# A change to a kernel

A Trainium2 kernel in Tile for eight cores. Each change is traced through the code before it is run; then its result is given, and at the end why.

## The inputs

From the reference program:

~~~python
D_MODEL = 1024
BATCH = 1
SEQ = 256
DEPTH = 2
D_MIX = D_MODEL
D_RG = D_MIX // 2
RG_BLOCKS = 8
RG_BLOCK_W = D_RG // RG_BLOCKS
CONV_W = 4
RG_C = 8.0
GLA_HEADS = 4
GLA_VD = D_MIX - D_RG
GLA_KD = GLA_VD // 2
GLA_DK = GLA_KD // GLA_HEADS
GLA_DV = GLA_VD // GLA_HEADS
GLA_RANK = 16
GLA_TAU = 16.0
GLA_CHUNK = 64
D_IN = 2 * D_RG + 2 * GLA_KD + 2 * GLA_VD + GLA_RANK
D_FF = 2816
N_EXPERTS = 8
TOP_K = 2
N_DENSE = (DEPTH + 1) // 2
N_MOE = DEPTH // 2
EPS = 1e-6
kernel_name = "hybrid_rglru_gla_moe_adaln_trunk"
_drawn_inputs = setup_float32
def setup_float32(seed: int = 0) -> dict:
    key = jax.random.key(0)
    ks = jax.random.split(key, 32)
    def nrm(k, shape, scale):
        return scale * jax.random.normal(k, shape, jnp.float32)
    a0 = jax.random.uniform(ks[13], (DEPTH, D_RG), jnp.float32, 0.9, 0.999)
    a_root = a0 ** (1.0 / RG_C)
    rg_lambda = jnp.log(a_root) - jnp.log1p(-a_root)
    return {
        "x": nrm(ks[0], (BATCH, SEQ, D_MODEL), 1.0),
        "c": nrm(ks[1], (BATCH, D_MODEL), 1.0),
        "ada_w": nrm(ks[2], (DEPTH, D_MODEL, 6 * D_MODEL), 0.5 * D_MODEL ** -0.5),
        "ada_b": nrm(ks[3], (DEPTH, 6 * D_MODEL), 0.01),
        "norm_mix_g": 1.0 + nrm(ks[4], (DEPTH, D_MODEL), 0.05),
        "norm_ffn_g": 1.0 + nrm(ks[5], (DEPTH, D_MODEL), 0.05),
        "w_in": nrm(ks[6], (DEPTH, D_MODEL, D_IN), D_MODEL ** -0.5),
        "rg_conv_w": nrm(ks[7], (DEPTH, CONV_W, D_RG), CONV_W ** -0.5),
        "rg_conv_b": nrm(ks[8], (DEPTH, D_RG), 0.01),
        "rg_wa": nrm(ks[9], (DEPTH, RG_BLOCKS, RG_BLOCK_W, RG_BLOCK_W), RG_BLOCK_W ** -0.5),
        "rg_ba": nrm(ks[10], (DEPTH, D_RG), 0.01),
        "rg_wx": nrm(ks[11], (DEPTH, RG_BLOCKS, RG_BLOCK_W, RG_BLOCK_W), RG_BLOCK_W ** -0.5),
        "rg_bx": nrm(ks[12], (DEPTH, D_RG), 0.01),
        "rg_lambda": rg_lambda,
        "gla_wg2": nrm(ks[14], (DEPTH, GLA_RANK, GLA_KD), GLA_RANK ** -0.5),
        "gla_bg": nrm(ks[15], (DEPTH, GLA_KD), 0.1),
        "gla_norm_g": 1.0 + nrm(ks[16], (DEPTH, GLA_DV), 0.05),
        "w_out": nrm(ks[17], (DEPTH, D_MIX, D_MODEL), D_MIX ** -0.5),
        "ffn_w1": nrm(ks[18], (N_DENSE, D_MODEL, D_FF), D_MODEL ** -0.5),
        "ffn_w3": nrm(ks[19], (N_DENSE, D_MODEL, D_FF), D_MODEL ** -0.5),
        "ffn_w2": nrm(ks[20], (N_DENSE, D_FF, D_MODEL), D_FF ** -0.5),
        "router_w": nrm(ks[21], (N_MOE, D_MODEL, N_EXPERTS), D_MODEL ** -0.5),
        "moe_w1": nrm(ks[22], (N_MOE, N_EXPERTS, D_MODEL, D_FF), D_MODEL ** -0.5),
        "moe_w3": nrm(ks[23], (N_MOE, N_EXPERTS, D_MODEL, D_FF), D_MODEL ** -0.5),
        "moe_w2": nrm(ks[24], (N_MOE, N_EXPERTS, D_FF, D_MODEL), D_FF ** -0.5),
        "final_g": 1.0 + nrm(ks[25], (D_MODEL,), 0.05),
    }
def setup_float32(seed=0):
    import zlib
    import numpy as np
    out = dict(_drawn_inputs(seed))
    spreads = {}
    factors = {'rg_conv_b': 4.403, 'rg_ba': 64.0, 'rg_bx': 44.518, 'gla_bg': 3.915, 'gla_norm_g': 3.926}
    for name, (base, spread) in spreads.items():
        noise = np.random.default_rng([zlib.crc32(name.encode()), seed]).standard_normal(out[name].shape)
        drawn = base * np.exp(spread * noise) if base else spread * noise
        out[name] = __import__('jax').numpy.asarray(drawn.astype(out[name].dtype))
    for name, factor in factors.items():
        out[name] = (out[name] * factor).astype(out[name].dtype)
    return out
def setup_inputs():
    return {k: jnp.asarray(v).astype(jnp.bfloat16) for k, v in setup_float32(0).items()}
~~~

## The kernel

This version passes the check below. Parts that the changes do not touch are left out, as marked.

~~~python
import ml_dtypes
import numpy as np
from concourse import mybir
import concourse.bass as bass
BF = mybir.dt.bfloat16
F32 = mybir.dt.float32
I32 = mybir.dt.int32
U8 = mybir.dt.uint8
ACT = mybir.ActivationFunctionType
ALU = mybir.AluOpType
AX = mybir.AxisListType
G8 = [list(range(8))]
ALL = ("core_a", "core_b", "hbm")
# ... lines 14 to 19 stand in the diff
        "ada_w": (None, ALL, None),
        "rg_conv_w": (None, None, ALL),
        "rg_conv_b": (None, ALL),
        "rg_wa": (None, ALL, None, None),
        "rg_ba": (None, ALL),
        "rg_wx": (None, ALL, None, None),
        "rg_bx": (None, ALL),
        "rg_lambda": (None, ALL),
        "gla_wg2": (None, None, ("core_a", "core_b")),
        "gla_bg": (None, ("core_a", "core_b")),
        "gla_norm_g": (None, "hbm"),
# ... lines 31 to 39 stand in the diff
    out = outs[0]
    V, S, T, P, SP = nc.vector, nc.scalar, nc.tensor, nc.gpsimd, nc.sync
    DATA = mybir.DependencyReason.DATA
    def after(i, j, cls=mybir.DependencyClass.NoSync):
        tc.add_manual_dep(i.ins, j.ins.name, mybir.DependencyInfo(cls, DATA), reason="order")
    def table(i):
        S.add_instruction(mybir.InstLoadActFuncSet(
            act_func_set_id=i, name=nc.get_next_instruction_name(), engine=mybir.EngineType.Activation))
    def act(o, i, func, **k):
        return S.activation(o, i, func, **k)
# ... lines 50 to 52 left out
    table(SET_LN_EXP)
    bulk = []
    hold = []
    def load(o, i, ahead=3):
        d_ = SP.dma_start(out=o, in_=i)
        if len(bulk) >= ahead:
            after(d_, bulk[-ahead], mybir.DependencyClass.Sync)
        while hold:
            after(d_, hold.pop(), mybir.DependencyClass.Sync)
        bulk.append(d_)
    jj, ii = np.meshgrid(np.arange(128), np.arange(128), indexing="ij")
    tri = (jj < ii).astype(np.float32)
    iota = np.repeat(np.arange(256, dtype=np.float32)[None, :], 128, axis=0)
# ... lines 66 to 75 stand in the diff
    colc[:64, 1], colc[64:, 1] = 1.5957691216057308, 1.0
    colc[:64, 2], colc[64:, 2] = 1.5957691216057308 * 0.044715, 0.0
    colc[:, 3] = np.float32(1.0 + 2.0 ** -23)
    idc = nc.inline_tensor(np.concatenate([np.eye(128, dtype=np.float32), colc], axis=1), "ident_cols_c")
    pid = SP.partition_id()
    head = pid // 2
    with (
        tc.sbuf_pool(name="cst", bufs=1) as cst,
        tc.sbuf_pool(name="wts", bufs=1) as wts,
        tc.sbuf_pool(name="act", bufs=1) as acp,
        tc.sbuf_pool(name="rot", bufs=2) as rot,
        tc.psum_pool(name="pers", bufs=1) as pers,
        tc.psum_pool(name="ps", bufs=4) as psp,
    ):
        def psf():
            return psp.tile([128, 512], F32, tag="ps", name="psf")
        def psb():
            return psp.tile([128, 1024], BF, tag="ps", name="psb")
        bank = [pers.tile([128, 512], F32, name=f"bank{i}") for i in range(4)]
        cT = cst.tile([128, 1], BF, name="cT")
        SP.dma_start(out=cT[:], in_=ins["c"].rearrange("o p -> p o"))
        xt = acp.tile([128, 2, 1024], BF, tag="E0", name="xt")
        SP.dma_start(out=xt[:, 0, :], in_=ins["x"][0, 0:128, :])
        adaw = [[None] * 3 for _ in range(2)]
        for l in range(2):
            for q in range(3):
                adaw[l][q] = wts.tile([128, 2048], BF, tag=f"A{l}{q}", name=f"adaw{l}{q}")
        idcol = cst.tile([128, 136], F32, name="idcol")
        idf, col = idcol[:, 0:128], idcol[:, 128:136]
        AB = cst.tile([96, 128], BF, name="AB")
        SP.dma_start(out=adaw[0][0][:], in_=ins["ada_w"][0, :, 0:2048])
        SP.dma_start(out=xt[:, 1, :], in_=ins["x"][0, 128:256, :])
        NR = cst.tile([40, 128], BF, name="NR")
        VR = cst.tile([32, 128], BF, name="VR")
        WMt = cst.tile([64, 2, 192], BF, name="WM")
        WM = [WMt[:, l] for l in range(2)]
        wg2t = cst.tile([16, 2, 64], BF, name="wg2")
        wg2 = [wg2t[:, l] for l in range(2)]
        mask = cst.tile([128, 384], U8, name="mask")
        rw = cst.tile([128, 8, 8], BF, name="rw")
        ti = cst.tile([128, 384], BF, name="ti")
        trib, iotab = ti[:, 0:128], ti[:, 128:384]
        xo = acp.tile([32, 1024], BF, tag="rc0", name="xo")
        V.memset(VR[:], 0.0)
        SP.dma_start(out=VR[6:14, 0:64], in_=ins["rg_conv_w"].rearrange("l t c -> (l t) c"))
        SP.dma_start(out=VR[0:2, 0:64], in_=ins["rg_lambda"][:, :])
        SP.dma_start(out=VR[4:6, 0:64], in_=ins["rg_conv_b"][:, :])
        SP.dma_start(out=NR[0:16, :], in_=ins["norm_mix_g"].rearrange("l (k p) -> (l k) p", p=128))
        def small_loads_a():
            P.dma_start(out=idcol[:], in_=idc[:, :])
            P.dma_start(out=AB[:], in_=ins["ada_b"].rearrange("l (j p) -> (l j) p", p=128))
            P.dma_start(out=VR[2:4, 0:64], in_=ins["rg_bx"][:, :])
            P.dma_start(out=VR[2:4, 64:128], in_=ins["rg_ba"][:, :])
            P.dma_start(out=VR[14:16, 0:64], in_=ins["gla_bg"][:, :])
            P.dma_start(out=VR[16:18, 64:128], in_=ins["gla_norm_g"][:, :])
            P.dma_start(out=WMt[:, :, 0:64], in_=ins["rg_wx"][:, 0].rearrange("l p e -> p l e"))
            P.dma_start(out=WMt[:, :, 64:128], in_=ins["rg_wa"][:, 0].rearrange("l p e -> p l e"))
            P.dma_start(out=wg2t[:], in_=ins["gla_wg2"].rearrange("l p c -> p l c"))
        def small_loads_c():
            P.dma_start(out=mask[:], in_=mskc[:, :])
            P.dma_start(out=ti[:], in_=tic[:, :])
            P.dma_start(out=NR[16:32, :], in_=ins["norm_ffn_g"].rearrange("l (k p) -> (l k) p", p=128))
            P.dma_start(out=NR[32:40, :], in_=ins["final_g"].rearrange("(k p) -> k p", p=128))
            P.dma_start(out=rw[:], in_=ins["router_w"][0].rearrange("(k p) e -> p k e", p=128))
        win, wout, wfr = [None] * 2, [None] * 2, [None] * 2
        def load_win(l):
            w = wts.tile([128, 8, 512], BF, tag=f"win{l}", name=f"win{l}")
            wf = cst.tile([128, 8, 16], BF, name=f"wf{l}")
            win[l], wfr[l] = w, wf
            src = ins["w_in"][l].rearrange("(k p) c -> p k c", p=128)
# ... lines 146 to 154 left out
            return [lambda: load(wf[:], src[:, :, 2560:2576])] + [
                lambda o=o, c0=c0, n=n: load(w[:, :, o:o + n], src[:, :, bass.ds(c0, n)]) for o, c0, n in cols]
        def load_wout(l):
            wo = wts.tile([128, 1024], BF, tag=f"wout{l}", name=f"wout{l}")
            wout[l] = wo
            return [lambda: load(wo[0:64, :], ins["w_out"][l, bass.ds(pid * 64, 64), :]),
                    lambda: load(wo[64:128, :], ins["w_out"][l, bass.ds(512 + pid * 64, 64), :])]
        for f_ in load_win(0):
            f_()
        SP.dma_start(out=xo[:], in_=ins["x"][0, bass.ds(pid * 32, 32), :])
        for q in (1, 2):
            load(adaw[0][q][:], ins["ada_w"][0, :, q * 2048:(q + 1) * 2048])
        for f_ in load_wout(0):
            f_()
        w1s = wts.tile([128, 2816], BF, tag="F1", name="w1s")
        w3s = wts.tile([128, 2816], BF, tag="F3", name="w3s")
        w2s = wts.tile([128, 3072], BF, tag="F2", name="w2s")
        w1v, w3v = (t[:].rearrange("p (k c) -> p k c", k=8) for t in (w1s, w3s))
        w2v = w2s[:].rearrange("p (m c) -> p m c", m=3)
        load(w1v, ins["ffn_w1"][0].rearrange("(k p) c -> p k c", p=128))
        load(w3v, ins["ffn_w3"][0].rearrange("(k p) c -> p k c", p=128))
# ... lines 176 to 182 stand in the diff
        todo += w1_ + load_wout(1) + [
            lambda: load(ohs[:], ohc[bass.ds(pid, 1), :, :].rearrange("o p e -> (o p) e"))]
        def loads(n, dep):
            hold.append(dep)
# ... lines 187 to 215 stand in the diff
        ones = cst.tile([128, 128], BF, name="ones")
        rx = acp.tile([64, 260], BF, name="rx")
        sT = acp.tile([128, 384], BF, name="sT")
        La = acp.tile([64, 256], F32, name="La")
        cs = cst.tile([128, 4], F32, name="cs")
        cact = cst.tile([128, 1], BF, name="cact")
        epst = cst.tile([128, 1], F32, name="epst")[:]
        mods = [cst.tile([128, 48], F32, name=f"mod{l}") for l in range(2)]
        Am = [cst.tile([128, 8], F32, name=f"Am{l}") for l in range(2)]
        Af = [cst.tile([128, 8], F32, name=f"Af{l}") for l in range(2)]
        ng = cst.tile([128, 72], F32, name="ng")
# ... lines 227 to 234 left out
        def mod_tiles(n, tag):
            mp = cst.tile([128, n], F32, name=f"mp{tag}")
            mr = cst.tile([128, 8, 48], F32, tag="mr", name=f"mr{tag}")
            return mp[:], mr[:].rearrange("p r f -> p (r f)")[:, 0:8 * n].rearrange("p (r f) -> p r f", r=8)
        def mod_mm(l, q0, q1, mp):
            n = (q1 - q0) * 16
            pm = psf()
            T.matmul(pm[:, 0:n], AB[:], id8[:, l * 48 + q0 * 16:l * 48 + q1 * 16], start=True, stop=False, skip_group_check=True)
            for q in range(q0, q1):
                for j in range(16):
                    cidx = (q - q0) * 16 + j
                    T.matmul(pm[:, cidx:cidx + 1], adaw[l][q][:, j * 128:(j + 1) * 128], cact[:], start=False, stop=True, skip_group_check=True)
            V.tensor_copy(mp, pm[:, 0:n])
        def mod_sum(l, q0, q1, mv):
            V.tensor_reduce(mods[l][:, q0 * 16:q1 * 16], mv.rearrange("p r f -> p f r"), AX.X, ALU.add)
        def mkA(dst, l, m, goff):
            V.scalar_tensor_tensor(dst[:], mods[l][:, m * 8:(m + 1) * 8], 1.0, ng[:, goff:goff + 8], ALU.add, ALU.mult)
        fold = {}
        def fold_f(l, part=None):
            if part in (None, 0):
                pw = psb()
                for k in range(8):
                    T.transpose(pw[0:16, k * 128:(k + 1) * 128], wfr[l][:, k, :], idb[:])
                fold[l] = acp.tile([16, 1024], BF, tag="rc1", name="wft")
                act(fold[l][:], pw[0:16, :], ACT.Copy)
            if part in (None, 1):
                pf = psf()
                for k in range(8):
                    T.matmul(pf[:, k * 64:(k + 1) * 64], fold[l][:, k * 128:(k + 1) * 128], wg2[l], start=True, stop=True)
                act(win[l][:, :, 0:64], pf[:].rearrange("p (k c) -> p k c", k=8), ACT.Copy)
        WT, bri, cneg = [], [], []
        sp_ = {}
        def small_a(l):
            V.tensor_copy(WM[l][:, 128:192], idf[0:64, 0:64])
            wt = cst.tile([64, 4, 192], BF, name=f"WT{l}")
            for t in range(4):
                V.tensor_scalar(wt[:, t, :], WM[l], vt[0:64, 6 + l * 4 + t:7 + l * 4 + t], None, ALU.mult)
            WT.append(wt)
            cbb = cst.tile([64, 1], BF, name=f"cbb{l}")
            V.tensor_copy(cbb[:], vt[0:64, 4 + l:5 + l])
            sp_[l] = cbb
        def small_b(l):
            cbb = sp_[l]
            y = cst.tile([64, 6], F32, name=f"sp{l}")
# ... lines 279 to 281 left out
            pb = psf()
            T.matmul(pb[:, 0:1], WM[l][:, 0:128], cbb[:], start=True, stop=True)
            b = cst.tile([128, 1], F32, name=f"bri{l}")
            V.tensor_tensor(b[:], pb[:, 0:1], vt[:, 2 + l:3 + l], ALU.add)
            bri.append(b)
            V.tensor_scalar(y[:, 3:4], vt[0:64, l:l + 1], -1.0, 0.0, ALU.mult, ALU.max)
            V.tensor_tensor(y[:, 4:5], y[:, 3:4], y[:, 2:3], ALU.add)
            cn = cst.tile([64, 2], F32, name=f"cneg{l}")
            V.tensor_scalar(cn[:, 0:1], y[:, 4:5], -8.0, None, ALU.mult)
            V.tensor_scalar(cn[:, 1:2], y[:, 4:5], -16.0, None, ALU.mult)
            cneg.append(cn)
        def warm(n, rhs=None, o=None):
            rhs = ti[:] if rhs is None else rhs
            pw_ = psf() if o is None else o
            for _ in range(n):
                T.matmul(pw_[:, 0:rhs.shape[1]], ones[:], rhs, start=True, stop=True)
        xn = acp.tile([128, 2, 1024], BF, tag="E1", name="xn")
        ssx = cst.tile([128, 8], F32, name="ssx")
# ... lines 300 to 305 left out
        V.memset(ones[:], 1.0)
        V.memset(rx[:], 0.0)
        for i in range(4):
            V.memset(bank[i][:, 256:512], 0.0)
        P.memset(La[:], 0.0)
        V.tensor_scalar(cs[:, 3:4], cT[:], -40.0, None, ALU.max)
        act(cs[:, 0:1], cs[:, 3:4], ACT.Exp, scale=-1.0)
        V.tensor_scalar(cs[:, 1:2], cs[:, 0:1], 1.0, None, ALU.add)
        V.reciprocal(cs[:, 2:3], cs[:, 1:2])
        V.tensor_mul(cact[:], cs[:, 2:3], cs[:, 3:4])
        V.tensor_copy(idb[:], idf)
        V.tensor_scalar(id8[:], idf[0:96, 0:96], 0.125, None, ALU.mult)
        def norm_x(i):
            if i == 0:
                V.scalar_tensor_tensor(xn[:, i, :], xt[:, i, :], 1.0, xt[:, i, :], ALU.mult, ALU.mult, accum_out=ssx[:, i:i + 1])
# ... lines 321 to 324 left out
        def scale_x(i):
            V.tensor_scalar(xn[:, i, :], xt[:, i, :], ssx[:, 4 + i:5 + i], None, ALU.mult)
        pks = [psb(), psb()]
        def turn_x(i):
            for k in range(8):
                T.transpose(pks[k // 4][:, (k % 4) * 256 + i * 128:(k % 4) * 256 + (i + 1) * 128], xn[:, i, k * 128:(k + 1) * 128], idb[:])
        warm(12, rhs=sT[:], o=bank[0])
# ... lines 332 to 335 left out
        with tc.collective(replica_groups=G8, shared_outs=[mv], sems=1) as cc:
# ... lines 337 to 339 left out
            pt2 = psb()
            T.transpose(pt2[:, 0:32], VR[:, :], idb[0:32, 0:32])
            T.transpose(pt2[:, 32:48], NR[0:16, :], idb[0:16, 0:16])
# ... lines 343 to 351 left out
            warm(3, rhs=sT[:], o=bank[0])
# ... lines 353 to 355 left out
        for k in (0, 4, 1, 5, 2, 3, 6, 7):
            src = pks[k // 4][:, (k % 4) * 256:(k % 4 + 1) * 256]
            if k in (0, 1, 2, 3, 7):
                V.tensor_scalar(hT[k], src, Am[0][:, k:k + 1], mods[0][:, k:k + 1], ALU.mult, ALU.add)
            else:
                act(hT[k], src, ACT.Identity, bias=mods[0][:, k:k + 1], scale=Am[0][:, k:k + 1])
        small_b(0)
        def late():
            po = psb()
            for k in range(8):
                T.transpose(po[:, k * 32:(k + 1) * 32], xo[:, k * 128:(k + 1) * 128], idb[0:32, 0:32])
            V.tensor_copy(xT[:].rearrange("p k t -> p (k t)"), po[:, 0:256])
            pt = psb()
            T.transpose(pt[:, 0:40], NR[:, :], idb[0:40, 0:40])
            V.tensor_copy(ng[:, 16:40], pt[:, 16:40])
        def b3(ap, n):
            return ap.unsqueeze(2).to_broadcast([ap.shape[0], ap.shape[1], n])
        def t256(tag, p=128, dt=F32):
            return acp.tile([128, 256 if dt == F32 else 512], dt, tag=tag, name=tag)
        def mixer(l, rhs, tok, between=None):
            w = win[l]
            z1, z3, z2, zv = bank
# ... lines 378 to 385 left out
            V.tensor_scalar(t2, z1[0:64, 0:256], bg, 0.0, ALU.add, ALU.min)
# ... lines 387 to 389 left out
            xc, gq = t256("m7"), t256("m8")
            V.tensor_tensor_scan(bs, t2, t1, 0.0, ALU.add, ALU.subtract)
# ... lines 392 to 394 left out
            P.tensor_scalar(gq[:], gq[:], col[:, 2:3], col[:, 1:2], ALU.mult, ALU.add)
            P.tensor_tensor(gq[:], gq[:], xc[:], ALU.mult)
            pri, pu = psf(), psf()
# ... lines 398 to 409 left out
            V.tensor_tensor(d.rearrange("p (c t) -> p c t", t=64), bs4, bs4[:, :, 31:32].to_broadcast([64, 4, 64]), ALU.subtract)
# ... lines 411 to 413 left out
            V.tensor_scalar(sx[:], pri[:, 0:256], bri[l][:], -40.0, ALU.add, ALU.max)
            C = acp.tile([64, 4, 4], F32, name="C")
            V.tensor_tensor(C[:], bs4[:, :, 31:32].to_broadcast([64, 4, 4]), bs4[:, :, 31].unsqueeze(1).to_broadcast([64, 4, 4]), ALU.subtract)
# ... lines 417 to 429 left out
            V.tensor_tensor(kl[:].rearrange("p c t -> p (c t)"), z2[64:128, 0:256], e2, ALU.mult)
            V.scalar_tensor_tensor(ql[:], z2[0:64, 0:256], 0.125, e1, ALU.mult, ALU.mult)
            kk = [None]
            for m, n in ((1, 2), (2, 2), (3, 4)):
                t_ = acp.tile([64, n, 64], BF, name=f"kk{m}")
                V.tensor_tensor(t_[:], kl[:, 0:n, :], C[:, m, 0:n].unsqueeze(2).to_broadcast([64, n, 64]), ALU.mult)
                kk.append(t_)
# ... lines 437 to 444 left out
            pss = psf()
# ... lines 446 to 452 left out
            if tok is None:
                pv = psb()
                for i in range(2):
                    T.transpose(pv[:, i * 128:(i + 1) * 128], vf[:, i * 128:(i + 1) * 128], idb[:])
# ... lines 457 to 460 left out
            V.scalar_tensor_tensor(y, La[:], 0.5, sx[0:64, :], ALU.mult, ALU.subtract)
            act(y, y, ACT.Exp)
            V.scalar_tensor_tensor(gq[:], gq[:], vt[:, 16 + l:17 + l], xc[:], ALU.mult, ALU.mult)
            oT = psf()
# ... lines 465 to 470 left out
            pn = psf()
            T.matmul(pn[:, 0:256], ones[:], osq[:], start=True, stop=True)
            V.scalar_tensor_tensor(y, pu[0:64, 0:256], vt[0:64, 4 + l:5 + l], y, ALU.add, ALU.mult)
            V.tensor_tensor(gq[64:128, :], oT[0:64, 0:256], gq[64:128, :], ALU.mult)
            hh = t256("m3")[0:64, :]
            V.tensor_tensor_scan(hh, a, y, 0.0, ALU.mult, ALU.add)
            rs = t256("m4")[64:128, :]
            act(rs, pn[64:128, 0:256], ACT.Ln, bias=epst[64:128, :], scale=1.0 / 128)
            act(rs, rs, ACT.Exp, scale=-0.5)
            mix = acp.tile([128, 256], BF, name="mix")
            V.tensor_tensor(mix[0:64, :], hh, gq[0:64, :], ALU.mult)
            V.tensor_tensor(mix[64:128, :], gq[64:128, :], rs, ALU.mult)
            warm(5, rhs=ti[:])
            return mix
        class Reduce:
            def __init__(self, extra=None):
                self.extra = extra
                self.snd = [rot.tile([128, 8, 4, 32], BF, name="snd") for _ in range(2)]
# ... lines 489 to 496 left out
            def put(self, g, pt_, perm=False):
                h, o = g // 2, (g % 2) * 2
                dst = self.snd[h][:, :, o:o + 2, :].rearrange("p s k t -> p k s t")
                src = pt_[:, 0:512].rearrange("p (k s t) -> p k s t", k=2, s=8)
                if g % 2 == 0:
                    V.tensor_copy(dst, src)
                else:
                    self.last = act(dst, src, ACT.Copy)
# ... lines 505 to 508 left out
            def finish(self, nwarm=0):
# ... lines 510 to 516 left out
                for h in range(2):
                    pr = psf()
                    for r in range(8):
                        T.matmul(pr[:, 0:128], idb[:], self.rcv[h][:, r, :], start=r == 0, stop=r == 7)
                    self.prs[h] = pr
        sent = []
        def residual(rd, gt, h):
            k4 = slice(h * 4, h * 4 + 4)
            tm = rot.tile([128, 4, 32], F32, name="tm")
            V.tensor_tensor(tm[:], rd.prs[h][:, 0:128].rearrange("p (k t) -> p k t", k=4), b3(gt[:, k4], 32), ALU.mult)
            V.tensor_tensor(xT[:, k4, :], xT[:, k4, :], tm[:], ALU.add)
        def resid_norm(rd, gt, A, nwarm=0):
            xs = acp.tile([128, 8, 32], BF, name="xs")
            xa = acp.tile([128, 8, 32], F32, name="xa")
            pn = psf()
            for h in range(2):
                k4 = slice(h * 4, h * 4 + 4)
                residual(rd, gt, h)
                act(xs[:, k4, :], xT[:, k4, :], ACT.Square)
                V.tensor_tensor(xa[:, k4, :], xT[:, k4, :], b3(A[:, k4], 32), ALU.mult)
            for k in range(8):
                T.matmul(pn[:, 0:32], ones[:], xs[:, k, :], start=k == 0, stop=k == 7)
            rs = rot.tile([128, 32], F32, name="rsn")
            act(rs[:], pn[:, 0:32], ACT.Ln, bias=epst, scale=1.0 / 1024)
            act(rs[:], rs[:], ACT.Exp, scale=-0.5)
            if nwarm:
                warm(nwarm)
            return xa, rs
        def mul_rs(dst, xa, rs, h):
            k4 = slice(h * 4, h * 4 + 4)
            V.tensor_tensor(dst, xa[:, k4, :], rs[:].unsqueeze(1).to_broadcast([128, 4, 32]), ALU.mult)
        def norm_gather(l, xa, rs, sh, tag, fill=None):
            ev = acp.tile([128, 2, 8, 4, 32], BF, tag=tag, name="ev")
            h = acp.tile([128, 2, 4, 32], BF, tag="hs", name="hsend")
# ... lines 551 to 558 stand in the diff
                if fill is not None:
                    fill()
                for f in range(2):
                    cc.wait_inc(cc.sems[f], inc, acquire=[o[f]])
            return lambda k: ev[:, k // 4, :, k % 4, :]
        def wout_partial(l, mix, rd):
            for g in range(4):
                pt_ = psf()
                for u in range(2):
                    k = g * 2 + u
                    T.matmul(pt_[:, u * 256:(u + 1) * 256], wout[l][:, k * 128:(k + 1) * 128], mix[:], start=True, stop=True)
                rd.put(g, pt_)
# ... lines 571 to 575 left out
        def early():
            late()
            rds.append(Reduce(ex))
# ... lines 579 to 588 left out
        xa, rs = resid_norm(rd, mods[0][:, 16:24], Af[0])
        exc = []
        def next_layer():
            fold_f(1, 0)
            exc.extend(mod_tiles(48, "c"))
            mod_mm(1, 0, 3, exc[0])
            fold_f(1, 1)
# ... lines 596 to 602 stand in the diff
                for k in range(8):
                    T.matmul(pa[0:n, j * 256:(j + 1) * 256], wv[:, k, o:o + n], evk(k), start=k == 0, stop=k == 7)
            ft = rot.tile([128, 256], F32, tag="r1k", name="ft")
            act(ft[0:n, :], pa[0:n, 0:256], ACT.Silu)
            V.tensor_tensor(fa[0:n, m, :], ft[0:n, :], pa[0:n, 256:512], ALU.mult)
        table(SET_LN_EXP)
        rd = Reduce(exc)
        rd.send_extra()
        for g in range(4):
            pt_ = psf()
            for u_ in range(2):
                kk = g * 2 + u_
                for m, n in enumerate((128, 128, 96)):
                    T.matmul(pt_[:, u_ * 256:(u_ + 1) * 256], w2v[0:n, m, kk * 128:(kk + 1) * 128], fa[0:n, m, :], start=m == 0, stop=m == 2)
            rd.put(g, pt_)
            if g % 2:
                rd.send(g // 2)
        loads(2, rd.last)
        rd.finish(5)
        mod_sum(1, 0, 3, exc[1])
        mkA(Am[1], 1, 1, 8)
        mkA(Af[1], 1, 4, 24)
# ... lines 625 to 630 stand in the diff
        P.tensor_copy(rwf[:], rw[:])
        rd = wout_partial(1, mix, rds[0])
        loads(5, rd.last)
        rd.finish(5)
# ... lines 635 to 777 stand in the diff
                rd.put(k // 2, p_)
                if k % 4 == 3:
                    rd.send(k // 4)
        for s_ in range(10):
            if s_ < 8:
                down(s_)
            if 0 <= s_ - 1 < 8:
# ... lines 785 to 790 left out
        pn = psf()
        pfn = psb()
# ... lines 793 to 795 left out
        for h in range(2):
            k4 = slice(h * 4, h * 4 + 4)
            residual(rd, gm, h)
            act(xs[:, k4, :], xT[:, k4, :], ACT.Square)
            V.tensor_tensor(xab[:, k4, :], xT[:, k4, :], b3(fg[:, k4], 32), ALU.mult)
        for k in range(4):
            T.transpose(pfn[0:32, k * 128:(k + 1) * 128], xab[:, k, :], idb[:])
        for k in range(8):
            T.matmul(pn[0:32, 0:1], xs[:, k, :], ones[:, 0:1], start=k == 0, stop=k == 7)
        for k in range(4, 8):
            T.transpose(pfn[0:32, k * 128:(k + 1) * 128], xab[:, k, :], idb[:])
        rs = rot.tile([128, 32], F32, name="rsn")[0:32, 0:1]
        act(rs, pn[0:32, 0:1], ACT.Ln, bias=epst[0:32, :], scale=1.0 / 1024)
        act(rs, rs, ACT.Exp, scale=-0.5)
        with tc.collective(replica_groups=G8, shared_outs=[fe[:, 0], fe[:, 1]], sems=2) as cc:
            for f in range(2):
                fo = acp.tile([32, 512], BF, tag=f"rc{f}", name=f"fo{f}")
                if f == 0:
                    V.tensor_scalar(fo[:], pfn[0:32, 0:512], rs, None, ALU.mult)
                else:
                    act(fo[:], pfn[0:32, 512:1024], ACT.Copy, scale=rs)
# ... lines 817 to 823 left out
~~~

## The check

Each version is built for the chip and then run in the instruction-level simulator with its race detector on. The run must end, and the outputs must be finite and agree with the reference within bounds. A version can fail by a data race, a semaphore race, a deadlock, NaN or inf, wrong values, a read of memory that it has not written, or a refusal by the build. The simulator fills memory that was never written with NaN and refuses most reads of bytes that still belong to an earlier tile. Tile gives a tile its slot at its first write; tiles of one tag take their slots in the order in which the code first writes them, while other ready work may be reordered; a deadlock over slots is found when the kernel is built.

## Change 1, to the kernel above

~~~diff
--- before.py
+++ after.py
@@ -14,6 +14,9 @@
 EPS = 1e-6
 SET_LN_EXP = 6
 SET_SILU = 18
+NE = 4
+FE = 704
+MT = [(o, 128) for o in range(0, 640, 128)] + [(576, 64)]
 def input_shard_spec():
     return {
         "c": (None, ALL),
@@ -31,9 +34,9 @@
         "ffn_w1": (None, None, ALL),
         "ffn_w3": (None, None, ALL),
         "ffn_w2": (None, ALL, None),
-        "moe_w1": (None, ("core_a", "core_b"), None, "hbm"),
-        "moe_w3": (None, ("core_a", "core_b"), None, "hbm"),
-        "moe_w2": (None, ("core_a", "core_b"), "hbm", None),
+        "moe_w1": (None, "core_a", None, ("core_b", "hbm")),
+        "moe_w3": (None, "core_a", None, ("core_b", "hbm")),
+        "moe_w2": (None, "core_a", ("core_b", "hbm"), None),
     }
 def kernel(tc, ins, outs):
     nc = tc.nc
@@ -66,10 +69,10 @@
     tic = nc.inline_tensor(np.concatenate([tri, iota], axis=1).astype(ml_dtypes.bfloat16), "tri_iota_c")
     low = (jj <= ii).astype(np.uint8)
     mskc = nc.inline_tensor(np.concatenate([low, np.ones((128, 128), np.uint8), low], axis=1), "mask_c")
-    oh = np.zeros((8, 128, 16), np.float32)
+    oh = np.zeros((8, 128, NE * 8), np.float32)
     for p in range(8):
-        for e in range(2):
-            oh[p, :, e * 8 + 2 * (p // 2) + e] = 1.0
+        for e in range(NE):
+            oh[p, :, e * 8 + NE * (p // 4) + e] = 1.0
     ohc = nc.inline_tensor(oh, "onehot_c")
     colc = np.zeros((128, 8), np.float32)
     colc[:64, 0], colc[64:, 0] = -8.0, -40.0
@@ -176,7 +179,7 @@
         load(w2v[:, 0:2, :], ins["ffn_w2"][0, 0:256, :].rearrange("(m p) c -> p m c", p=128))
         load(w2v[0:96, 2, :], ins["ffn_w2"][0, 256:352, :])
         load(adaw[1][0][:], ins["ada_w"][1, :, 0:2048])
-        ohs = cst.tile([128, 16], F32, name="ohs")
+        ohs = cst.tile([128, NE * 8], F32, name="ohs")
         w1_ = load_win(1)
         todo = [w1_.pop(0)]
         todo += [lambda q=q: load(adaw[1][q][:], ins["ada_w"][1, :, q * 2048:(q + 1) * 2048]) for q in (1, 2)]
@@ -187,29 +190,41 @@
             for _ in range(min(n, len(todo))):
                 todo.pop(0)()
             hold.clear()
-        mw1 = [[None] * 8 for _ in range(2)]
-        mw3 = [[None] * 8 for _ in range(2)]
-        mw2 = [None] * 22
-        def load_moe13(e, k):
-            for nm, d in (("moe_w1", mw1), ("moe_w3", mw3)):
-                t = wts.tile([128, 1408], BF, name=f"{nm}{e}{k}")
-                d[e][k] = t[:]
-                todo.append(lambda t=t, nm=nm: load(t[:], ins[nm][0, e, k * 128:(k + 1) * 128, :]))
-        for e in range(2):
-            for k in range(8):
-                load_moe13(e, k)
-        def load_moe2(u0, n, tag, width):
-            t = wts.tile([128, width], BF, tag=tag, name=f"mw2_{u0}")
+        mw1 = [[None] * 8 for _ in range(NE)]
+        mw3 = [[None] * 8 for _ in range(NE)]
+        mw2 = [[None] * len(MT) for _ in range(NE)]
+        def load_moe13(e, kp):
+            t = wts.tile([128, 4 * FE], BF, name=f"mw13_{e}{kp}")
+            for i, (nm, d) in enumerate((("moe_w1", mw1), ("moe_w3", mw3))):
+                for u in range(2):
+                    d[e][2 * kp + u] = t[:, (2 * i + u) * FE:(2 * i + u + 1) * FE]
+                src = ins[nm][0, e, kp * 256:(kp + 1) * 256, :].rearrange("(k p) c -> p k c", p=128)
+                dst = t[:, 2 * i * FE:(2 * i + 2) * FE].rearrange("p (k c) -> p k c", k=2)
+                todo.append(lambda dst=dst, src=src: load(dst, src))
+        for e in range(NE):
+            for kp in range(4):
+                load_moe13(e, kp)
+        def load_moe2(parts, tag, width):
+            t = wts.tile([128, width], BF, tag=tag, name=f"mw2_{tag}")
+            n = sum(p_[2] for p_ in parts)
             v = t[:, 0:n * 1024].rearrange("p (m c) -> p m c", c=1024)
-            for i in range(n):
-                mw2[u0 + i] = v[:, i, :]
-            spans = [(max(u0, 11 * e), min(u0 + n, 11 * e + 11), e) for e in range(2)]
+            jobs = []
+            u = 0
+            for e, m0, cnt_ in parts:
+                for i in range(cnt_):
+                    mw2[e][m0 + i] = v[:, u + i, :]
+                full = [m for m in range(m0, m0 + cnt_) if MT[m][1] == 128]
+                if full:
+                    jobs.append((v[:, u:u + len(full)], e, full[0] * 128, len(full), 128))
+                if len(full) < cnt_:
+                    jobs.append((v[64:128, u + cnt_ - 1:u + cnt_], e, 640, 1, 64))
+                    P.memset(v[0:64, u + cnt_ - 1, :], 0.0)
+                u += cnt_
             def go(h):
                 c = slice(h * 256, h * 256 + 256)
-                for a0, a1, e in spans:
-                    if a1 > a0:
-                        src = ins["moe_w2"][0, e, (a0 - 11 * e) * 128:(a1 - 11 * e) * 128, c]
-                        load(v[:, a0 - u0:a1 - u0, c], src.rearrange("(m p) c -> p m c", p=128))
+                for dst, e, r0, n_, w_ in jobs:
+                    src = ins["moe_w2"][0, e, r0:r0 + n_ * w_, c]
+                    load(dst[:, :, c], src.rearrange("(m p) c -> p m c", p=w_), 8)
             return go
         idb = cst.tile([128, 128], BF, name="idb")
         id8 = cst.tile([96, 96], BF, name="id8")
@@ -551,8 +566,9 @@
             o = [ev[:, f].rearrange("p r k t -> p r (k t)") for f in range(2)]
             with tc.collective(replica_groups=G8, shared_outs=o, sems=2) as cc:
                 for f in range(2):
+                    mul_rs(xa[:, f * 4:f * 4 + 4, :], xa, rs, f)
+                for f in range(2):
                     k4 = slice(f * 4, f * 4 + 4)
-                    mul_rs(xa[:, k4, :], xa, rs, f)
                     sent.append(V.tensor_tensor(h[:, f], xa[:, k4, :], b3(sh[:, k4], 32), ALU.add))
                     inc = cc.remote_dma_broadcast_einops(
                         o[f], h[:, f].rearrange("p k t -> p (k t)"), remote_sem=cc.sems[f], repeat="R p f -> S p R f")
@@ -596,7 +612,7 @@
             table(SET_SILU)
         evk = norm_gather(0, xa, rs, mods[0][:, 24:32], "E0", next_layer)
         loads(13, sent[-1])
-        fa = acp.tile([128, 3, 256], BF, name="fa")
+        fa = acp.tile([128, 3, 256], BF, tag="fa", name="fa")
         for m, (o, n) in enumerate(((0, 128), (128, 128), (256, 96))):
             pa = psf()
             for j, wv in enumerate((w1v, w3v)):
@@ -625,6 +641,10 @@
         xa, rs = resid_norm(rd, mods[0][:, 40:48], Am[1])
         evk1 = norm_gather(1, xa, rs, mods[1][:, 0:8], "E1", lambda: warm(10))
         loads(11, sent[-1])
+        goes = [load_moe2([(0, 0, 4)], "win0", 4096), load_moe2([(0, 4, 2)], "A00", 2048)]
+        for i, tag in enumerate(("A01", "A02", "A10", "A11", "A12", "F1", "F3")):
+            goes.append(load_moe2([(1 + i // 3, i % 3 * 2, 2)], tag, {"F": 2816, "A": 2048}[tag[0]]))
+        goes += [load_moe2([(3, 2, 3)], "F2", 3072), load_moe2([(3, 5, 1)], "w2x", 1024)]
         rds = []
         mix = mixer(1, evk1, None, lambda: rds.append(Reduce()))
         rwf = cst.tile([128, 8, 8], F32, name="rwf")
@@ -635,143 +655,157 @@
         xa, rs = resid_norm(rd, mods[1][:, 16:24], Af[1], 4)
         h2b = acp.tile([128, 8, 32], BF, tag="hs", name="h2b")
         pl = psf()
-        pt_ = psb()
+        pth = [psb(), psb()]
         hg = [acp.tile([128, 2, 512 + 8 * f], BF, tag=f"E{2 * f}", name=f"hg{f}") for f in range(2)]
         pay = [acp.tile([32, 512 + 8 * f], BF, tag=f"rc{f}", name=f"pay{f}") for f in range(2)]
         lg = acp.tile([32, 64], F32, name="lg")
         with tc.collective(replica_groups=G8, shared_outs=[t[:] for t in hg], sems=2) as cc:
             for f in range(2):
+                mul_rs(xa[:, f * 4:f * 4 + 4, :], xa, rs, f)
+            for f in range(2):
                 k4 = slice(f * 4, f * 4 + 4)
-                mul_rs(xa[:, k4, :], xa, rs, f)
                 V.tensor_tensor(xa[:, k4, :], xa[:, k4, :], b3(mods[1][:, 24 + f * 4:28 + f * 4], 32), ALU.add)
-            P.tensor_copy(h2b[:, 0:4, :], xa[:, 0:4, :])
-            act(h2b[:, 4:8, :], xa[:, 4:8, :], ACT.Copy)
-            for k in range(4):
-                T.matmul(pl[0:32, 0:8], xa[:, k, :], rwf[:, k, :], start=k == 0, stop=False)
-            for k in range(4, 8):
-                T.matmul(pl[0:32, 0:8], xa[:, k, :], rwf[:, k, :], start=False, stop=k == 7)
-            for k in range(4):
-                T.transpose(pt_[0:32, k * 128:(k + 1) * 128], h2b[:, k, :], idb[:])
-            for k in range(4, 8):
-                T.transpose(pt_[0:32, k * 128:(k + 1) * 128], h2b[:, k, :], idb[:])
+                act(h2b[:, k4, :], xa[:, k4, :], ACT.Copy)
+                for k in range(f * 4, f * 4 + 4):
+                    T.matmul(pl[0:32, 0:8], xa[:, k, :], rwf[:, k, :], start=k == 0, stop=k == 7)
+            for k in range(8):
+                T.transpose(pth[k // 4][0:32, (k % 4) * 128:(k % 4 + 1) * 128], h2b[:, k, :], idb[:])
             V.max(lg[:, 8:16], pl[0:32, 0:8])
             V.tensor_scalar(lg[:, 16:17], lg[:, 8:9], -1.0, None, ALU.mult)
-            act(pay[0][:], pt_[0:32, 0:512], ACT.Copy)
             act(lg[:, 24:32], pl[0:32, 0:8], ACT.Exp, bias=lg[:, 16:17])
+            act(pay[0][:], pth[0][0:32, 0:512], ACT.Copy)
             inc = [cc.remote_dma_broadcast_einops(
                 hg[0][:], pay[0][:], remote_sem=cc.sems[0], repeat="R (a j) f -> S (R a) j f", sizes={"j": 2})]
-            V.tensor_copy(pay[1][:, 0:512], pt_[0:32, 512:1024])
+            table(SET_SILU)
             V.scalar_tensor_tensor(lg[:, 32:40], pl[0:32, 0:8], lg[:, 9:10], lg[:, 24:32], ALU.is_ge, ALU.mult, accum_out=lg[:, 18:19])
+            V.tensor_copy(pay[1][:, 0:512], pth[1][0:32, 0:512])
             V.reciprocal(lg[:, 19:20], lg[:, 18:19])
             i_pay = V.tensor_scalar(pay[1][:, 512:520], lg[:, 32:40], lg[:, 19:20], None, ALU.mult)
-            table(SET_SILU)
             inc.append(cc.remote_dma_broadcast_einops(
                 hg[1][:], pay[1][:], remote_sem=cc.sems[1], repeat="R (a j) f -> S (R a) j f", sizes={"j": 2}))
             warm(8)
             for f in range(2):
                 cc.wait_inc(cc.sems[f], inc[f], acquire=[hg[f][:]])
-        gs = acp.tile([128, 2, 2, 8], F32, name="gs")
-        i_gs = V.tensor_tensor(gs[:], hg[1][:, :, 512:520].unsqueeze(2).to_broadcast([128, 2, 2, 8]),
-                               ohs[:].rearrange("p (e f) -> p e f", e=2).unsqueeze(1).to_broadcast([128, 2, 2, 8]), ALU.mult)
+        gs = acp.tile([128, 2, NE, 8], F32, name="gs")
+        for j in range(2):
+            V.tensor_tensor(gs[:, j], hg[1][:, j, 512:520].unsqueeze(1).to_broadcast([128, NE, 8]),
+                            ohs[:].rearrange("p (e f) -> p e f", e=NE), ALU.mult)
         loads(99, i_pay)
-        goes = [load_moe2(0, 4, "win0", 4096)]
-        for i in range(6):
-            goes.append(load_moe2(4 + 2 * i, 2, f"A{i // 3}{i % 3}", 2048))
-        for i, (tag, n) in enumerate((("F1", 2816), ("F3", 2816), ("F2", 3072))):
-            goes.append(load_moe2(16 + 2 * i, 2, tag, n))
         for h in range(4):
             for go in goes:
                 go(h)
-        gt = acp.tile([128, 2, 2], F32, name="gt")
+        gt = acp.tile([128, 2, NE], F32, name="gt")
         V.tensor_reduce(gt[:], gs[:], AX.X, ALU.add)
-        selb = acp.tile([128, 2, 2], BF, name="selb")
+        selb = acp.tile([128, 2, NE], BF, name="selb")
         V.tensor_scalar(selb[:], gt[:], 0.0, None, ALU.is_gt)
-        sel = acp.tile([128, 2, 2], F32, name="sel")
+        sel = acp.tile([128, 2, NE], F32, name="sel")
         V.tensor_scalar(sel[:], gt[:], 0.0, None, ALU.is_gt)
         pp = psf()
-        T.matmul(pp[:, 4:6], ones[:], selb[:, 0, :], start=True, stop=False, skip_group_check=True)
-        T.matmul(pp[:, 4:6], ones[:], selb[:, 1, :], start=False, stop=True, skip_group_check=True)
-        T.matmul(pp[:, 0:2], trib, selb[:, 0, :], start=False, stop=True, skip_group_check=True)
-        T.matmul(pp[:, 2:4], ones[:], selb[:, 0, :], start=False, stop=False, skip_group_check=True)
-        T.matmul(pp[:, 2:4], trib, selb[:, 1, :], start=False, stop=True, skip_group_check=True)
-        cnt = acp.tile([1, 4], I32, name="cnt")
-        V.tensor_scalar(cnt[:, 0:2], pp[0:1, 4:6], 1.0, None, ALU.max)
-        pos = acp.tile([128, 2, 2], F32, name="pos")
-        V.tensor_copy(pos[:].rearrange("p a b -> p (a b)"), pp[:, 0:4])
+        c0 = slice(2 * NE, 3 * NE)
+        T.matmul(pp[:, c0], ones[:], selb[:, 0, :], start=True, stop=False, skip_group_check=True)
+        T.matmul(pp[:, c0], ones[:], selb[:, 1, :], start=False, stop=True, skip_group_check=True)
+        T.matmul(pp[:, 0:NE], trib, selb[:, 0, :], start=False, stop=True, skip_group_check=True)
+        T.matmul(pp[:, NE:2 * NE], ones[:], selb[:, 0, :], start=False, stop=False, skip_group_check=True)
+        T.matmul(pp[:, NE:2 * NE], trib, selb[:, 1, :], start=False, stop=True, skip_group_check=True)
+        cnt = acp.tile([1, 2], I32, name="cnt")
+        V.tensor_scalar(cnt[:, 0:1], pp[0:1, 2 * NE:2 * NE + 1], 1.0, None, ALU.max)
+        pos = acp.tile([128, 2, NE], F32, name="pos")
+        V.tensor_copy(pos[:].rearrange("p a b -> p (a b)"), pp[:, 0:2 * NE])
         G = wts.tile([128, 2, 2, 256], BF, tag="wout0", name="G")
-        for e in range(2):
+        Gw = wts.tile([128, 2, 2, 256], BF, tag="wout1", name="Gw")
+        GT = acp.tile([128, 8, 256], BF, tag="E1", name="GT")
+        def one_hots(e):
             for j in range(2):
-                V.tensor_scalar(G[:, j, e, :], iotab, pos[:, j, e:e + 1], sel[:, j, e:e + 1], ALU.is_equal, ALU.mult)
-        cntf = acp.tile([1, 2], F32, name="cntf")
-        V.tensor_scalar(cntf[:], pp[0:1, 4:6], 128.5, 255.0, ALU.is_gt, ALU.mult)
-        V.tensor_scalar(cnt[:, 2:4], cntf[:], 1.0, None, ALU.add)
-        sr = [T.shape_register(e) for e in range(4)]
-        def count(i):
-            n = T.value_load(cnt[0:1, i:i + 1], min_val=1, max_val=256)
-            T.move_shape([sr[i]], [[(1, n)]])
-        for e in range(2):
-            count(e)
+                V.tensor_scalar(G[:, e % 2, j, :], iotab, pos[:, j, e:e + 1], sel[:, j, e:e + 1], ALU.is_equal, ALU.mult)
+            for j in range(2):
+                P.tensor_scalar(Gw[:, e % 2, j, :], iotab, pos[:, j, e:e + 1], gt[:, j, e:e + 1], ALU.is_equal, ALU.mult)
+        one_hots(0)
+        cntf = acp.tile([1, 2 * NE], F32, name="cntf")
+        V.tensor_scalar(cntf[:, 0:NE], pp[0:1, c0], 1.0, -1.0, ALU.max, ALU.add)
+        V.scalar_tensor_tensor(cntf[:, NE:NE + 1], cntf[:, 2:3], 256.0, cntf[:, 1:2], ALU.mult, ALU.add)
+        V.scalar_tensor_tensor(cnt[:, 1:2], cntf[:, 3:4], 65536.0, cntf[:, NE:NE + 1], ALU.mult, ALU.add)
+        sr = [T.shape_register(e) for e in range(2 * NE)]
         def dmm(e, o, lhsT, rhs, **k):
             T.matmul(o.shape_from_register(sr[e]), lhsT, rhs.shape_from_register(sr[e]), **k)
-        xg = [acp.tile([128, 512], BF, tag=f"m{k}", name=f"xg{k}") for k in range(8)]
-        for k in range(8):
-            b = bank[k % 4]
-            for e in range(2):
-                for j in range(2):
-                    dmm(e, b[:, e * 256:(e + 1) * 256], hg[k // 4][:, j, (k % 4) * 128:(k % 4 + 1) * 128], G[:, j, e, :], start=j == 0, stop=j == 1)
-            if k % 2 == 0:
-                V.tensor_copy(xg[k][:], b[:])
-            else:
-                act(xg[k][:], b[:], ACT.Copy)
-        Gw = wts.tile([128, 2, 2, 256], BF, tag="wout1", name="Gw")
-        for e in range(2):
-            for j in range(2):
-                P.tensor_scalar(Gw[:, j, e, :], iotab, pos[:, j, e:e + 1], gt[:, j, e:e + 1], ALU.is_equal, ALU.mult)
-        GT = acp.tile([128, 8, 256], BF, tag="E1", name="GT")
-        ma_ = wts.tile([128, 8, 2, 256], BF, tag="win1", name="ma")
-        ma = [ma_[:, m] for m in range(8)] + [acp.tile([128, 2, 256], BF, tag=f"m{m}", name=f"ma{m}")[:] for m in (8, 9, 10)]
+        xg = {}
+        def gather(e):
+            for kp in range(4):
+                b = psf()
+                for u in range(2):
+                    k = kp * 2 + u
+                    for j in range(2):
+                        dmm(e, b[:, u * 256:(u + 1) * 256], hg[k // 4][:, j, (k % 4) * 128:(k % 4 + 1) * 128], G[:, e % 2, j, :], start=j == 0, stop=j == 1)
+                xg[e, kp] = acp.tile([128, 512], BF, tag=f"m{e % 2 * 4 + kp}", name=f"xg{e}{kp}")
+                if kp % 2 == 0:
+                    act(xg[e, kp][:], b[:], ACT.Copy)
+                else:
+                    V.tensor_copy(xg[e, kp][:], b[:])
+        n0 = T.value_load(cnt[0:1, 0:1], min_val=1, max_val=256)
+        T.move_shape([sr[0]], [[(1, n0)]])
+        gather(0)
+        nw = T.value_load(cnt[0:1, 1:2], min_val=0, max_val=2 ** 24 - 1)
+        ns = [n0, nw % 256 + 1, nw // 256 % 256 + 1, nw // 65536 + 1]
+        for e in range(1, NE):
+            T.move_shape([sr[e]], [[(1, ns[e])]])
+        for e in range(NE):
+            T.move_shape([sr[NE + e]], [[(1, (ns[e] + 127) // 256 * 255 + 1)]])
+        ma_ = wts.tile([128, 16, 256], BF, tag="win1", name="ma")
+        mas = [ma_[:, i] for i in range(16)]
+        for tag in ("m8", "m9", "m10", "fa"):
+            t = acp.tile([128, 3 if tag == "fa" else 2, 256], BF, tag=tag, name=f"ma_{tag}")
+            mas += [t[:, 0], t[:, 1]]
         it = 0
-        for e in range(2):
-            count(2 + e)
-            for m in range(11):
+        for e in range(NE):
+            for m, (mo, mw) in enumerate(MT):
                 b = bank[it % 4]
-                it += 1
                 for j, w in enumerate((mw1, mw3)):
                     for k in range(8):
-                        dmm(e, b[:, j * 256:(j + 1) * 256], w[e][k][:, m * 128:(m + 1) * 128], xg[k][:, e * 256:(e + 1) * 256], start=k == 0, stop=k == 7)
+                        dmm(e, b[:, j * 256:(j + 1) * 256], w[e][k][:, mo:mo + 128], xg[e, k // 2][:, (k % 2) * 256:(k % 2 + 1) * 256], start=k == 0, stop=k == 7)
                 ft = rot.tile([128, 256], F32, tag="r1k", name="ft")
                 act(ft[:], b[:, 0:256], ACT.Silu)
-                V.tensor_tensor(ma[m][:, e, :], ft[:], b[:, 256:512], ALU.mult)
-            pg = psb()
-            for s in range(2):
-                for j in range(2):
-                    T.transpose(pg[:, s * 256 + j * 128:s * 256 + (j + 1) * 128], Gw[:, j, e, s * 128:(s + 1) * 128], idb[:])
-            V.tensor_copy(GT[:, e * 2:e * 2 + 2, :].rearrange("p s (a j) -> p s j a", j=2),
-                          pg[:, 0:512].rearrange("p (s j a) -> p s j a", s=2, j=2))
+                V.tensor_tensor(mas[it], ft[:], b[:, 256:512], ALU.mult)
+                it += 1
+                if e + 1 < NE and m == 0:
+                    one_hots(e + 1)
+                if e + 1 < NE and m == 2:
+                    gather(e + 1)
+                if m == 3:
+                    pg = psb()
+                    for s in range(2):
+                        for j in range(2):
+                            T.transpose(pg[:, s * 256 + j * 128:s * 256 + (j + 1) * 128], Gw[:, e % 2, j, s * 128:(s + 1) * 128], idb[:])
+                    V.tensor_copy(GT[:, e * 2:e * 2 + 2, :].rearrange("p s (a j) -> p s j a", j=2),
+                                  pg[:, 0:512].rearrange("p (s j a) -> p s j a", s=2, j=2))
         table(SET_LN_EXP)
         rd = Reduce()
-        ys_, py_, y_, pts = {}, {}, {}, {}
+        ys_, y_, pts = {}, {}, {}
         def down(k):
-            b = bank[k % 4]
-            for e in range(2):
-                for m in range(11):
-                    dmm(e, b[:, e * 256:(e + 1) * 256], mw2[e * 11 + m][:, k * 128:(k + 1) * 128], ma[m][:, e, :], start=m == 0, stop=m == 10)
-            y_[k] = rot.tile([128, 512], BF, tag="r1k", name="y")
-            act(y_[k][:], b[:], ACT.Copy)
+            for g in range(2):
+                b = bank[(2 * k + g) % 4]
+                for i in range(2):
+                    e = 2 * g + i
+                    for m, (mo, mw) in enumerate(MT):
+                        dmm(e, b[:, i * 256:(i + 1) * 256], mw2[e][m][:, k * 128:(k + 1) * 128], mas[e * len(MT) + m], start=m == 0, stop=m == len(MT) - 1)
+                y_[k, g] = acp.tile([128, 512], BF, tag=f"m{k % 2 * 2 + g}", name="y")
+                if k == 7 and g == 1:
+                    V.tensor_copy(y_[k, g][:], b[:])
+                else:
+                    act(y_[k, g][:], b[:], ACT.Copy)
         def turn(k):
             py = psb()
-            for s in range(4):
-                T.transpose(py[:, s * 128:(s + 1) * 128], y_[k][:, s * 128:(s + 1) * 128], idb[:])
-            ys_[k] = rot.tile([128, 512], BF, name="ys")
-            V.tensor_copy(ys_[k][:], py[:, 0:512])
+            for g in range(2):
+                for s in range(4):
+                    T.transpose(py[:, (g * 4 + s) * 128:(g * 4 + s + 1) * 128], y_[k, g][:, s * 128:(s + 1) * 128], idb[:])
+                ys_[k, g] = acp.tile([128, 512], BF, tag=f"m{4 + k % 2 * 2 + g}", name="ys")
+                V.tensor_copy(ys_[k, g][:], py[:, g * 512:(g + 1) * 512])
         def scatter(k):
             if k % 2 == 0:
                 pts[k // 2] = psf()
             p_ = pts[k // 2]
-            for n, s in enumerate((0, 2, 1, 3)):
-                o_, l_ = p_[:, (k % 2) * 256:(k % 2 + 1) * 256], ys_[k][:, s * 128:(s + 1) * 128]
+            for n, s in enumerate((0, 2, 4, 6, 1, 3, 5, 7)):
+                o_, l_ = p_[:, (k % 2) * 256:(k % 2 + 1) * 256], ys_[k, s // 4][:, s % 4 * 128:(s % 4 + 1) * 128]
                 if s % 2:
-                    dmm(2 + s // 2, o_, l_, GT[:, s, :], start=False, stop=n == 3)
+                    dmm(NE + s // 2, o_, l_, GT[:, s, :], start=False, stop=n == 7)
                 else:
                     T.matmul(o_, l_, GT[:, s, :], start=n == 0, stop=False)
             if k % 2:
~~~

### Trace

1. The hunks in order.
- Constants `NE = 4`, `FE = 704`, `MT` (six entries).
- Expert weights are split by `core_a` for experts and by `("core_b", "hbm")` for columns.
- One-hot table width 32, and `ohs` with it.
- Expert weight tiles `mw13_*`; `load_moe2` takes parts, memsets half tiles on P and passes `ahead=8`.
- `norm_gather` does both `mul_rs` calls first.
- `fa` gets tag "fa".
- `goes` is built before `mixer(1, ...)`; new tag "w2x".
- Router: two `psb` tiles, Scalar casts, `table(SET_SILU)` earlier.
- Dispatch: four experts, packed counts, eight shape registers, `gather(e)` through `psf()` instead of `bank`, per-expert `G`/`Gw` halves.
- Expert loop, `mas` in win1, m8, m9, m10 and "fa".
- `down`/`turn`/`scatter` with y in m0–m3 and ys in m4–m7.

2. Do the shard and the one-hot agree? Previously core p held experts 2*(p//2)+e, so `core_a`, `core_b`, `hbm` run from the high bit to the low bit. Now core p holds 4*(p//4)+e with 2816/4 = 704 columns, and `oh[p, :, e * 8 + NE * (p // 4) + e]` matches. The order of the column slices does not matter, since the reduce sums all eight cores and w1, w3 and w2 slice alike. Closed.

3. The last row tile, (576, 64). Matmul columns `mo:mo + 128` are 576..703, inside 704. Rows 0..63 repeat columns 576..639. The matching `mw2` rows are zeroed by `P.memset(v[0:64, u + cnt_ - 1, :], 0.0)`, and rows 64..127 get w2 rows 640..703. No column is counted twice.

4. Parts of `goes`. win0 holds (0,0..3) and A00 (0,4..5). The loop has i=0 A01 (1,0), i=1 A02 (1,2), i=2 A10 (1,4), i=3 A11 (2,0), i=4 A12 (2,2), i=5 F1 (2,4), i=6 F3 (3,0). Then F2 is (3,2..4) and w2x (3,5). All 24 are present once. Widths are 4096, 2048, 2048 of 2816, 3072 and 1024, and each fits.
Memsets fall on A00, A10, F1 and w2x. Could a memset sit ahead of a reader and deadlock? The last readers are `mod_mm` for adaw00 and adaw10, and the dense FFN for w1s, all emitted before the memsets. win0 has no memset, and its first write is in `go`, after the mixer. Closed.

5. Counts of queued loads. Before: 2*8*2 = 32. Now: 4*4*2 = 32, each 128 x 1408 elements. The `loads(13)`, `loads(11)`, `loads(5)` and `loads(2)` calls therefore pop the same positions. `load(..., 8)` only loosens the Sync edge. Closed.

6. Space. Expert tiles: 32*2816 = 90112 bytes before, 16*5632 = 90112 now. w2x adds 2048; the old rot "ys" gave 2*1024 = 2048 back. Small tiles add a few hundred bytes. The total cannot be formed from the printed lines, and the growth is small.

7. `mul_rs` hoisting. Both calls write separate k halves of `xa`, and each later add reads its own half after that write. Values do not change.

8. Router. `pl` accumulates k=0..7 with one start and one stop, alone in its bank. `pth[0]` and `pth[1]` each take four transposes at columns 0..511, and pays read `[0:32, 0:512]`. PSUM slots: pl, two pth and the warm tile make four. The Exp precedes `table(SET_SILU)` on Scalar, and the Copy needs no special set, since the Trainium skill's ScalarE page says copy appears in every set. Closed.

9. Positions. `pp[:, 8:12]` has the only start, which clears the bank's bits. Columns 0:4 and 4:8 then overwrite on first write, and 4:8 adds on the second, as the Trainium skill's PSUM page states for disjoint columns. `pos` reads 0:8. Correct.

10. Packed counts. cntf 0..3 = max(n,1)-1, at most 255. Then c2*256+c1 and c3*65536+that give at most 2^24-1, exact in fp32. Unpacking by % and // recovers n. `(n + 127) // 256 * 255 + 1` gives 1 for n=128 and 256 for n=129, like the old 128.5 test. Whether eight shape registers exist is not shown by the printed lines; this stays a small open risk.

11. `gather`. `b = psf()` takes a rotating slot of tag "ps". Writers: `dmm(e, b[:, u * 256:(u + 1) * 256], ...)` with the free size from `sr[e]`. Reader: `act(xg[e, kp][:], b[:], ACT.Copy)`, all 512 columns. Is every column read written under this tile? For e=0, kp=0: u=0 writes columns 0..n0-1, u=1 writes 256..256+n0-1.
256 tokens with two choices over eight experts average 64 per expert. At n0=64 that writes 128 of 512 columns, leaving 64..255 and 320..511. An expert would need all 256 tokens to fill the tile, which cannot hold for all four.

12. Could something else fill those columns? There is no memset of `b`. `start` clears bits and not data. The four "ps" slots were used before by `pl`, `pth`, the warm tile and `pp`, so the unwritten columns hold an earlier tile's bytes. The old code gathered into `b = bank[k % 4]`, persistent tiles whose upper halves were zeroed by `V.memset(bank[i][:, 256:512], 0.0)` and whose lower halves had been written under the same tile. That protection goes with the move to `psf()`.

13. Would the stale columns matter to values? Expert matmuls read `xg` only to the same n, so the numbers would survive. The check, however, refuses most reads of bytes that still belong to an earlier tile, whatever the later use. The suspicion stands, unless ownership is judged by the static 256-column shape, which the printed lines do not show.

14. Expert loop slots. `one_hots(e+1)` at m=0 writes the other half of `G` and `Gw`; the transposes for e at m=3 read half e%2, rewritten only at e+1, m=0, later in order. xg[2] takes m0–m3 at e=1, m=2, after e=0's last read; xg[3] takes m4–m7 after e=1. `mas` has 16 + 4*2 = 24 entries, as needed. Banks here are persistent, so full reads are of their own bytes.

15. Down phase. y[0] in m0/m1 follows e=2's reads; y[2] at trip 2 follows turn(0) at trip 1. ys[k] alternates m4/m5 and m6/m7; the scatter call itself is among left-out lines. In `scatter`, s=0 starts with all 256 columns, so its later `dmm` adds onto written columns and the `psf` tile is complete. For s=7: expert 3, second half, register NE+3, ys g=1 columns 384..511. Correct.

16. Ranking. Indices, weights and slots hold. The one fault found is in `gather(0)`: a full-width read of a rotating PSUM tile written only to n0 columns, met on every schedule as soon as an expert has under 256 tokens. The forecast is a refused read of another tile's leftover bytes, with some doubt over how finely ownership is tracked.

Verdict before the run: it reads memory that it has not written, or goes out of bounds (chance of passing: 27 in 100).

### Result

The version read memory that it had not written, or went out of bounds.

~~~text
concourse.bass_interp.WorkerFailure: Worker process crashed during simulation: 1 (exit code 1), 2 (exit code 1), 3 (exit code 1), 4 (exit code 1), 5 (exit code 1), 6 (exit code 1), 7 (exit code 1), 8 (exit code 1)
Worker 1 raised RuntimeError: Attempt to read data for psum tensor psf_1356 (id: 70) accessed memory that's potentially conflicting with
- psf_1128 (line 94, id: 59)
- psf_1155 (line 94, id: 62)
- psb_1195 (line 96, 
~~~

## Trying a fix

Steps 11 to 13 found this fault. psf_1356, likely a tile of `gather`, is the one read; psf_1128, psf_1155 and psb_1195 are the earlier tiles whose bytes conflict, and there the message is cut. `b` must be wholly written before the 512-column copy, without giving up the rotating tile.

~~~diff
--- before.py
+++ after.py
@@ -732,4 +732,5 @@
             for kp in range(4):
                 b = psf()
+                V.memset(b[:], 0.0)
                 for u in range(2):
                     k = kp * 2 + u
~~~

The memset writes all 512 columns before the matmuls, whose `start` clears bits and not data, so both copies read bytes of their own tile. Banks are zeroed likewise. No slot or space is added. The banks of the expert loop and of `down` persist, and `scatter` writes its whole tile. The risk left is what the stop hid: the packed counts, the later gathers and slot reuse in the last phase. Chance of passing: 83 in 100.

The patched version passed the check.

The pass confirms the cause and that `psf_1356` belonged to `gather`; the patched version was not run on a chip. The patch only quiets the check: every byte that the copies read is now written under their own tile, but the columns that it fills feed no result, with or without the memset. Each gather tile's matmuls now wait for a Vector write. "Banks are zeroed likewise" holds only for `V.memset(bank[i][:, 256:512], 0.0)`, the upper halves. No other printed place needs mending.

## Why change 1 failed

The rule, most reads of bytes that still belong to an earlier tile are refused, is the checker's, stated under "The check". Before the change the four persistent `bank` tiles, which never change slots, kept these copies within it: `warm(12, rhs=sT[:], o=bank[0])` writes the lower half of `bank[0]` in full, and the writers of the other three lower halves are likely in lines left out.

By the code only the checker objects: expert matmuls read `xg` through `rhs.shape_from_register(sr[e])`, so on a chip (not run) the leftovers reach no result.

The trace in hindsight. The forecast was right, and steps 11 to 13 decided it. The two runs settle step 13's doubt about "the static 256-column shape": ownership follows the bytes really written, since a memset of the whole tile is all that the patched version adds.

Step 12's "whose lower halves had been written under the same tile" is shown for `bank[0]` alone; for the other three banks it rests on left-out lines. Step 6 formed no total, and the patched version leaves the SBUF tiles alone, so its pass settles that they fit. Step 10's open question about eight shape registers is settled too, as the patched version keeps them.

To carry over. When a tile of a rotating pool is written through a register-held shape, check that every column its reader takes has been written under that same tile, by the matmuls or by a fill.
